# A change to a kernel

A Trainium2 kernel in raw Bass. Each change is traced through the code before it is run; then its result is given, and at the end why.

## The inputs

From the reference program:

~~~python
D_MODEL = 1024
BATCH = 1
SEQ = 256
DEPTH = 2
CTX_LEN = 256
GRID_W = 64
GLA_HEADS = 4
GLA_DK = 64
GLA_DV = 128
GLA_KW = GLA_HEADS * GLA_DK
GLA_VW = GLA_HEADS * GLA_DV
DECAY_RANK = 16
GATE_NORMALIZER = 16.0
CHUNK = 64
CONV_CH = D_MODEL - GLA_VW
CONV_K = 3
MIX_W = GLA_VW + CONV_CH
PROJ_SIZES = (GLA_KW, GLA_KW, GLA_VW, GLA_VW, DECAY_RANK, DECAY_RANK, CONV_CH, CONV_CH, CONV_CH)
PROJ_W = sum(PROJ_SIZES)
D_FF = 2816
N_EXPERTS = 8
TOP_K = 2
D_FF_EXPERT = 3584
N_DENSE = (DEPTH + 1) // 2
N_MOE = DEPTH // 2
EPS = 1e-6
kernel_name = "hybrid_gla_shortconv_moe_dit"
_drawn_inputs = setup_inputs
def setup_inputs(seed: int = 0) -> dict:
    key = jax.random.key(seed)
    ks = iter(jax.random.split(key, 32))
    nrm = lambda shape, scale: jax.random.normal(next(ks), shape, jnp.float32) * scale
    gain = lambda shape: 1.0 + nrm(shape, 0.02)
    d = D_MODEL
    return {
        "x": nrm((BATCH, SEQ, d), 1.0),
        "c": nrm((BATCH, d), 1.0),
        "ctx": nrm((BATCH, CTX_LEN, d), 1.0),
        "c_ctx": nrm((d,), 1.0),
        "w_mod": nrm((DEPTH, d, 6 * d), d ** -0.5),
        "b_mod": nrm((DEPTH, 6 * d), 0.02),
        "g_mix_pre": gain((DEPTH, d)),
        "g_mix_post": gain((DEPTH, d)),
        "w_in": nrm((DEPTH, d, PROJ_W), d ** -0.5),
        "w_decay": nrm((DEPTH, 2, DECAY_RANK, GLA_KW), DECAY_RANK ** -0.5),
        "b_decay": nrm((DEPTH, 2, GLA_KW), 0.5),
        "gla_norm": gain((DEPTH, GLA_DV)),
        "conv_w": nrm((DEPTH, CONV_K, CONV_CH), CONV_K ** -0.5),
        "w_out": nrm((DEPTH, MIX_W, d), MIX_W ** -0.5),
        "g_ffn_pre": gain((DEPTH, d)),
        "g_ffn_post": gain((DEPTH, d)),
        "w1": nrm((N_DENSE, d, D_FF), d ** -0.5),
        "w3": nrm((N_DENSE, d, D_FF), d ** -0.5),
        "w2": nrm((N_DENSE, D_FF, d), D_FF ** -0.5),
        "w_router": nrm((N_MOE, d, N_EXPERTS), d ** -0.5),
        "e_w1": nrm((N_MOE, N_EXPERTS, d, D_FF_EXPERT), d ** -0.5),
        "e_w3": nrm((N_MOE, N_EXPERTS, d, D_FF_EXPERT), d ** -0.5),
        "e_w2": nrm((N_MOE, N_EXPERTS, D_FF_EXPERT, d), D_FF_EXPERT ** -0.5),
    }
def setup_inputs(seed=0):
    import zlib
    import numpy as np
    out = dict(_drawn_inputs(seed))
    spreads = {}
    factors = {'gla_norm': 4.047}
    for name, (base, spread) in spreads.items():
        noise = np.random.default_rng([zlib.crc32(name.encode()), seed]).standard_normal(out[name].shape)
        drawn = base * np.exp(spread * noise) if base else spread * noise
        out[name] = __import__('jax').numpy.asarray(drawn.astype(out[name].dtype))
    for name, factor in factors.items():
        out[name] = (out[name] * factor).astype(out[name].dtype)
    return out
~~~

## The kernel

This version passes the check below. Parts that the changes do not touch are left out, as marked.

~~~python
from contextlib import ExitStack
from itertools import islice
import numpy as np
import concourse.bass as bass
from concourse import mybir
F32 = mybir.dt.float32
BF16 = mybir.dt.bfloat16
F32R = mybir.dt.float32r
I32 = mybir.dt.int32
U8 = mybir.dt.uint8
ALU = mybir.AluOpType
ACT = mybir.ActivationFunctionType
# ... lines 13 to 16 left out
KD = D // P
CTX, SEQ = 256, 256
TOK = CTX + SEQ
TT = SEQ // P
DEPTH = 2
HEADS, DK, DV = 4, 64, 128
RT = HEADS * DK // P
RANK = 16
CHUNK = 64
NCH = TOK // CHUNK
NG = TOK // P
GATE_NORM = 16.0
EPS = 1e-6
DFF = 2816
JF = DFF // P
NE = 8
DFE = 3584
JE = DFE // P
LEVELS = [32, 16, 8, 4, 2, 1]
COL = {"qk": 0, "v": 512, "g": 1024, "a": 1536, "B": 1568, "C": 2080, "h": 2592}
BM, GMP, GMO, GFP, GFO, BD, GN, CW, CC, CX = 0, 48, 56, 64, 72, 80, 84, 85, 97, 105
VROWS = 113
MODS = {"start": ((0, 0), (0, 1), (0, 2), (0, 3)), "keys": ((0, 4), (0, 5)), "added": ((0, 6), (0, 7)),
        "states": ((0, 8), (0, 9)), "outputs": ((0, 10), (0, 11), (1, 0)), "residual": ((1, 1), (1, 2)),
        "entry": ((1, 3),), "second": ((1, 4), (1, 5)), "entry1": ((1, 6),), "keys1": ((1, 7), (1, 8)),
        "states1": ((1, 9),), "last": ((1, 10), (1, 11))}
SLOTS = 4
CHUNKW = KD * 512
IN_AT = SLOTS * CHUNKW
HIGH_AT = IN_AT + KD * TOK
ROWS_AT = HIGH_AT + 3 * KD * P
RINGW = ROWS_AT + 1024
UNITS = 2 * JF
PAIRS = KD // 2
IN_UNITS = []
for L_ in range(DEPTH):
    IN_UNITS += [("qk", L_, p) for p in range(PAIRS)] + [("v", L_, p) for p in range(PAIRS)]
    IN_UNITS += [("g", L_, m) for m in range(4)] + [(w, L_, i) for i in range(4) for w in "ChB"]
    IN_UNITS += [("y", L_, m) for m in range(KD)]
PAIR_UNITS = [unit for unit in IN_UNITS if unit[0] in ("qk", "v") and unit[2] < PAIRS - 1]
IN_AT_UNIT = {unit: u for u, unit in enumerate(IN_UNITS)}
BLK = 512
# ... lines 59 to 65 stand in the diff
ROUNDS = [2 * KD // (4 // len(blocks)) for blocks in SPANS]
def gate_up(s):
    return [("gu", s, i) for i in range(ROUNDS[s])]
def downs(s):
    return [("dn", b, i) for b in SPANS[s] for i in range(2)]
ORDER = sum([gate_up(s) + (downs(s - 1) if s else []) for s in range(NS)], []) + downs(NS - 1)
PLACE = {piece: n for n, piece in enumerate(ORDER)}
PER = len(ORDER)
HIGHS = 3
STEPS = 2 * NB
SUMS = [(t, half) for half in range(2) for t in range(2)]
def big_step(b, t):
    blocks = SPANS[b // 2]
    return 4 * (b // 2) + t * len(blocks) + b % 2
gates_end = [("gu", s, ROUNDS[s] - 2) for s in range(NS)]
ups_end = [("gu", s, ROUNDS[s] - 1) for s in range(NS)]
turns_at = {("gu", s, ROUNDS[s] // 2 - 1): SPANS[s - 1] for s in range(1, NS)}
turns_at["dn", NB - 3, 1] = SPANS[NS - 1]
def lay_out(nc, eng, tag, count_of, few, few_end, mid, big, rest):
    root = nc.cur_bb
    chosen = count_of(eng, 0)
    eng.br_cond(chosen < FEW + 1, f"{tag}_few0", f"{tag}_wide0")
    nc.switch_bb(f"{tag}_wide0", parent=root)
    eng.br_cond(chosen < P + 1, f"{tag}_mid0", f"{tag}_big0")
    for e in range(NE):
        if e:
            nc.switch_bb(f"{tag}_to_mid{e}", parent=root)
            few_end(e - 1)
            eng.br(f"{tag}_mid{e}")
        nc.switch_bb(f"{tag}_mid{e}", parent=root)
        narrow_next = eng.mark_branch_hint_location() if e + 1 < NE else None
        mid(e)
        eng.br(f"{tag}_done{e}")
        done = nc.switch_bb(f"{tag}_done{e}", parent=root)
        if e + 1 < NE:
            chosen = count_of(eng, e + 1)
            eng.br_cond(chosen < FEW + 1, f"{tag}_few{e + 1}", f"{tag}_wide{e + 1}").branch_hint(narrow_next)
            wide = nc.switch_bb(f"{tag}_wide{e + 1}", parent=done)
            eng.br_cond(chosen < P + 1, f"{tag}_over{e + 1}", f"{tag}_big{e + 1}")
            nc.switch_bb(f"{tag}_over{e + 1}", parent=wide)
            eng.br(f"{tag}_mid{e + 1}")
# ... lines 107 to 134 left out
def plan():
# ... lines 136 to 142 left out
    def mods(place, banks=None):
        at = [0]
        def nxt():
            at[0] += 1
            return rot() if banks is None else banks[(at[0] - 1) % len(banks)]
        chunks = MODS[place]
        for n, ch in enumerate(chunks):
            use(("mrow", *ch), nxt(), ("mod", *ch))
            if n:
                use(("mcol", *chunks[n - 1]), nxt())
        use(("mcol", *chunks[-1]), nxt())
# ... lines 154 to 157 left out
    for n, ch in enumerate(start):
        use(("mrow", *ch), rot(), ("mod", *ch))
        if n:
            use(("mcol", *start[n - 1]), rot())
        if n == 2:
            use(("ssq", 0), 4)
    use(("mcol", *start[-1]), rot())
    for L in range(DEPTH):
# ... lines 166 to 237 left out
def hybrid_backbone(nc, x, c, ctx_in, c_ctx, w_mod, b_mod, g_mix_pre, g_mix_post, w_in, w_decay, b_decay, gla_norm,
# ... lines 239 to 260 left out
    for ch in chunk_order:
        i = min(range(SLOTS), key=lambda s: -1 if last_chunk[s] is None else chunk_last[last_chunk[s]])
# ... lines 263 to 266 left out
    with ExitStack() as stack:
# ... lines 268 to 275 left out
        ring, ring_r = sb_twice("ring", [P, RINGW])
        xT = sb("xT", [P, KD, TOK])
        hT, x_low = sb_twice("hT", [P, KD, TOK])
# ... lines 279 to 283 left out
        norms, norms_r = sb_twice("norms", [P, 6, TOK])
        sq, rs, tmp = norms[:, 0:2, :], norms[:, 2:4, :], norms[:, 4:6, :]
# ... lines 286 to 290 left out
        vecs = sb("vecs", [P, DEPTH, VROWS])
        modv = sb("modv", [P, DEPTH, 6, KD, 2])
# ... lines 293 to 303 left out
        def part(at, *dims, of=work):
            n = int(np.prod(dims))
            a = of[:, at:at + n]
# ... lines 307 to 309 left out
                a = a.rearrange("p (a b c) -> p a b c", a=dims[0], b=dims[1])
            if len(dims) == 4:
                a = a.rearrange("p (a b c d) -> p a b c d", a=dims[0], b=dims[1], c=dims[2])
            return a
        in_high = part(IN_AT, KD, TOK, of=ring_r)
        in_w_high = part(HIGH_AT, 3, KD * P, of=ring_r)
        mrow = ring[:, ROWS_AT:ROWS_AT + 512]
        wdec = ring[:, ROWS_AT + 512:ROWS_AT + 1024].rearrange("p (l n) -> p l n", l=DEPTH)
        qT = part(0, RT, TOK)
        kT = part(1024, RT, TOK)
        vtok = part(2048, NG, HEADS * DV)
        la = part(4096, 2, RT, TOK)
        kdt = part(4096, 2, NG, HEADS * DK)
        cum = part(6144, 2, RT, TOK)
        lvl = part(8192, 2, 2, RT, TOK)
        att = part(12288, 4, 4, P)
        a2 = work[:, 12288:12288 + 2 * TOK].rearrange("p (a b) -> p a b", a=2)
        states = hT[:, :, :].rearrange("p a b -> p (a b)").rearrange("p (d c r v) -> p d c r v", d=2, c=NCH, r=RT)
        ffh = part(0, JF, TOK)
        w_high = part(0, 3, KD, P, of=work_r)
        w2_parts = [part(at_, 3, 512, of=of) for of, at_ in ((ring_r, HIGH_AT), (ring_r, HIGH_AT + 1536), (work_r, 0),
                                                             (work_r, 1536))]
        w2_high, ff_high, ff_low = [[words[:, n, :] for words in w2_parts] for n in range(3)]
        def unit_high(u):
            return in_w_high[:, u - 3].rearrange("p (k n) -> p k n", k=KD) if 3 <= u < 6 else w_high[:, u % 3]
        htok = part(0, TT, D)
        xsel = part(2048, KD, P)
        xsel_high = part(0, KD, P, of=work_r)
        xsel_low = part(1024, KD, P, of=work_r)
        xsel2 = part(JF * TOK + 1024, KD, P)
        yslot = part(5120, 2, D)
        swt = part(7168, 2, SEQ)
        swt_up = part(7680, SEQ)
        swt2 = part(7936, SEQ)
        selg = part(8192, 2, TT, 256)
        selw = part(9216, 2, TT, 256)
        yacc = part(3072, TT, D)
        gate_diag, gate_rows = xT[:, :, 0:P], xT[:, :, P:2 * P]
        esg = part(10240, 2, BLK)
        slotno = part(13312, 256)
        before = part(13568, P)
# ... lines 351 to 363 stand in the diff
        xrow = mixT[:, :, :].rearrange("p a b -> p (a b)").rearrange("p (t d) -> p t d", t=NG)
        iota_i = work[:, 1024:1024 + P].bitcast(I32)
        iota_j = work[:, 1152:1152 + P].bitcast(I32)
        ixor = work[:, 1280:1280 + P].bitcast(I32)
        iota_t = work[:, 1408:1408 + TOK].bitcast(I32)
        iota_r = work[:, 1920:1921].bitcast(I32)
        itmp = work[:, 2048:2048 + P]
        iota_s = work[:, 12288:12288 + 256].bitcast(I32)
        iota_b = work[:, 12544:12544 + P].bitcast(I32)
        iota_e = work[:, 12672:12672 + NE * NE].bitcast(I32)
        osb = hT[:, :, :].rearrange("p a b -> p (a b)").rearrange("p (t d) -> p t d", t=NG)
        def slot(name, of=ring):
            i = slot_of[name]
            return of[:, i * CHUNKW:(i + 1) * CHUNKW]
        tile_ready = sem("tile_ready")
        mod_order = [name[1:] for name, _, _ in uses if name[0] == "mrow"]
        drained = [sem(f"bank{i}_drained") for i in range(8)]
        chunk_in = [sem(f"chunk_in{i}") for i in range(SLOTS)]
        rows_in = sem("rows_in")
        consts_in = [sem(f"consts_in{i}") for i in range(DEPTH)]
        router_in = sem("router_in")
        wdec_in = sem("wdec_in")
        vrow_clear = sem("vrow_clear")
        iota_done = sem("iota_done")
        consts_done = sem("consts_done")
        csil_ready = sem("csil_ready")
        sq_ready = sem("sq_ready")
        sq_used = sem("sq_used")
        rs_ready = sem("inverse_rms_ready")
        scaled = sem("scaled")
        mod_ready = sem("mod_ready")
        h_ready = sem("h_ready")
        high_row = sem("high_row")
        res_ready = sem("res_ready")
        lnz_ready = sem("lnz_ready")
        cum_ready = sem("cum_ready")
        diff_ready = sem("diff_ready")
        decay_ready = sem("decay_ready")
        level_ready = sem("level_ready")
        state_diff = sem("state_diff")
        state_exp = sem("state_exp")
# ... lines 405 to 422 left out
        sums_clear = sem("sums_clear")
        piece_in = [sem(f"piece_in{i}") for i in range(ESLOTS)]
        piece_free = [sem(f"piece_free{i}") for i in range(ESLOTS)]
# ... lines 426 to 479 left out
        def wait_tile(eng, name):
            eng.wait_ge(tile_ready, tile_at[name] + 1)
        def wait_drained(eng, name):
            eng.wait_ge(drained[bank_of[name]], nth_of[name] + 1)
        def drains(ins, name):
            ins.then_inc(drained[bank_of[name]], 1)
        def bank(name):
            return ps[bank_of[name]]
        def first_col(L):
            return 0 if L == 0 else CTX
        def unit_weights(u, of=ring):
            j = u // 2
            w = slot(("ff", j // 2), of).rearrange("p (w k n) -> p w k n", w=2, k=KD)
            return w[:, u % 2, :, (j % 2) * P:(j % 2 + 1) * P]
        def unit_tile(u):
            return ("ffu" if u % 2 else "ffg", u // 2)
        def in_chunk(u):
            kind, L, i = IN_UNITS[u]
            return ("wo", L, i // 4) if kind == "y" else (kind, L)
        def in_words(u, of=ring):
            kind, L, i = IN_UNITS[u]
            ch = in_chunk(u)
            w = slot(ch, of).rearrange("p (k n) -> p k n", k=KD)
            if kind in ("qk", "v"):
                return w[:, 2 * i:2 * i + 2, :]
            return w[:, :, (i % 4) * P:(i % 4 + 1) * P]
        def in_high_words(u):
            k, n = in_words(u).shape[1:]
            return in_w_high[:, u % 3, 0:k * n].rearrange("p (k n) -> p k n", k=k)
        def wait_used(eng, u):
            kind, L, i = IN_UNITS[u]
            if IN_UNITS[u] in PAIR_UNITS:
                eng.wait_ge(pair_used, PAIR_UNITS.index(IN_UNITS[u]) + 1)
            elif kind == "qk":
                wait_tile(eng, ("k", L, RT - 1))
            elif kind == "v":
                wait_tile(eng, ("v", L, NG - 1))
            else:
                wait_tile(eng, (kind, L, i))
        def wait_step_used(eng, d):
            if d % JF == JF - 1:
                wait_tile(eng, ("y2", 4 * (d // JF) + 3))
            else:
                eng.wait_ge(w2_used, d - d // JF + 1)
        def piece(e, key):
            at_ = e * PER + PLACE[key]
# ... lines 526 to 531 stand in the diff
            eng.wait_ge(piece_in[s], 16 * (turn_ + 1))
        free_count = [0] * ESLOTS
        freed_by = {}
        for e_ in range(NE):
            for key_ in ORDER:
                s_ = piece(e_, key_)[0]
                kind_, n_, i_ = key_
                if kind_ == "gu" and i_ == ROUNDS[n_] - 2:
                    freed_by[e_, key_] = (egate_ready, e_ * STEPS + 2 * SPANS[n_][-1] + 2)
                elif kind_ == "gu" and i_ == ROUNDS[n_] - 1:
                    freed_by[e_, key_] = (gu_ready, e_ * STEPS + 2 * SPANS[n_][-1] + 2)
                elif key_ == ("dn", NB - 1, 1):
                    freed_by[e_, key_] = (y_ready, STEPS * (e_ + 1))
                else:
                    free_count[s_] += 1
                    freed_by[e_, key_] = (piece_free[s_], free_count[s_])
        def frees(ins, e, key):
            if freed_by[e, key][0] is piece_free[piece(e, key)[0]]:
                ins.then_inc(piece_free[piece(e, key)[0]], 1)
        def wait_free(eng, at_):
            eng.wait_ge(*freed_by[at_ // PER, ORDER[at_ % PER]])
        def gate_bank(b):
            return ps[2 + b % 2]
        def up_bank(b):
            return ps[3] if len(SPANS[b // 2]) == 1 else ps[6 + b] if b < 2 else ps[4 + b % 2]
        def narrow_bank(b):
            return ps[(4 if b // 2 == 1 else 2) + b % 2]
        def rows(w, a, n):
            return w[:, a:a + n].rearrange("(k p) n -> p k n", p=P)
        def expert_rows(w, expert, r0, tiles, a, n):
            return w[0, expert, r0:r0 + tiles * P, a:a + n].rearrange("e (k p) n -> p (e k) n", p=P)
        def count_of(eng, e):
            if e == 0:
                return eng.value_load(cnt_i[0:1, 0:1], min_val=0, max_val=SEQ)
            if e == 1:
                eng.wait_ge(order_ready, 1)
            return eng.value_load(queue_i[0:1, 0, e:e + 1], min_val=0, max_val=SEQ)
        @block.sync
        def _(sp):
            for t in range(NG):
                src = ctx_in[0] if t < 2 else x[0]
                sp.dma_start(xrow[:, t, :], src[(t % 2) * P:(t % 2 + 1) * P, :]).then_inc(rows_in, 16)
            for ch in chunk_order:
                before_ = chunk_before[ch]
                if before_ is not None and before_[0] == "w2" and before_[2] < 2:
                    sp.wait_ge(w2_used, before_[1] * (JF - 1) + 8 * (before_[2] + 1))
                elif before_ is not None:
                    sp.wait_ge(tile_ready, chunk_last[before_] + 1)
                kind = ch[0]
                dst = slot(ch)
                full = chunk_in[slot_of[ch]]
                d3 = dst.rearrange("p (k n) -> p k n", k=KD)
                if kind == "mod":
                    sp.dma_start(d3, rows(w_mod[ch[1]], 512 * ch[2], 512)).then_inc(full, 16)
                elif kind == "a":
                    sp.dma_start(d3[:, :, 0:2 * RANK], rows(w_in[ch[1]], COL["a"], 2 * RANK)).then_inc(full, 16)
                elif kind in COL:
                    sp.dma_start(d3, rows(w_in[ch[1]], COL[kind], 512)).then_inc(full, 16)
                elif kind == "wo":
                    sp.dma_start(d3, rows(w_out[ch[1]], 512 * ch[2], 512)).then_inc(full, 16)
                elif kind == "ff":
                    d4 = dst.rearrange("p (w k n) -> p w k n", w=2, k=KD)
                    sp.dma_start(d4[:, 0], rows(w1[0], 256 * ch[1], 256)).then_inc(full, 16)
                    sp.dma_start(d4[:, 1], rows(w3[0], 256 * ch[1], 256)).then_inc(full, 16)
                else:
                    k0 = 8 * ch[2]
                    nk = min(8, JF - k0)
                    src = rows(w2[0][k0 * P:(k0 + nk) * P], 512 * ch[1], 512)
                    sp.dma_start(d3[:, 0:nk], src).then_inc(full, 16)
            for e in range(NE):
                expert = slice(0, 1)
                if e:
                    sp.wait_ge(order_ready, 1)
                    expert = bass.ds(sp.value_load(queue_i[0:1, 1, e:e + 1], min_val=0, max_val=NE - 1), 1)
                for key in ORDER:
                    s, turn_ = piece(e, key)
# ... lines 608 to 614 stand in the diff
                    kind, n, i = key
                    if kind == "gu":
                        tiles = 4 // len(SPANS[n])
                        width = PIECE // tiles
                        w = e_w3 if i % 2 else e_w1
                        src = expert_rows(w, expert, (i // 2) * tiles * P, tiles, 2 * BLK * n, width)
                        sp.dma_start(dst.rearrange("p (k n) -> p k n", k=tiles), src).then_inc(piece_in[s], 16)
                    else:
                        r0 = n * BLK + i * 2 * P
                        src = e_w2[0, expert, r0:r0 + 2 * P, :].rearrange("e (p k) n -> p (e k n)", k=2)
                        sp.dma_start(dst, src).then_inc(piece_in[s], 16)
            for i in range(4):
                wait_drained(sp, ("out", i))
                sp.dma_start(out[0, (i // 2) * P:(i // 2 + 1) * P, (i % 2) * 512:(i % 2 + 1) * 512],
                             osb[:, i // 2, (i % 2) * 512:(i % 2 + 1) * 512]).then_inc(stored, 16)
            sp.wait_ge(stored, 64)
        @block.gpsimd
        def _(pool):
            pool.memset(vrow, 0.0).then_inc(vrow_clear, 1)
            pool.iota(iota_i, pattern=[[1, P]], base=0, channel_multiplier=0).then_inc(iota_done, 1)
            pool.iota(iota_j, pattern=[[0, P]], base=0, channel_multiplier=1).then_inc(iota_done, 1)
            pool.iota(iota_t, pattern=[[0, NCH], [1, CHUNK]], base=0, channel_multiplier=0).then_inc(iota_done, 1)
            pool.iota(iota_r, pattern=[[1, 1]], base=0, channel_multiplier=1).then_inc(iota_done, 1)
            wait_drained(pool, ("y", DEPTH - 1, 0))
            pool.iota(iota_s, pattern=[[1, 256]], base=0, channel_multiplier=0).then_inc(iota2_done, 1)
# ... lines 640 to 647 stand in the diff
            def begin(name, ahead=0):
                assert tile_at[name] == at[0] + ahead, name
                if nth_of[name]:
                    pe.wait_ge(drained[bank_of[name]], nth_of[name])
                return bank(name)
            def end(ins):
                ins.then_inc(tile_ready, 1)
                at[0] += 1
            def weights(ch, **dims):
                pe.wait_ge(chunk_in[slot_of[ch]], chunk_value[ch])
                if not dims:
                    dims = {"k": KD}
                names = " ".join(dims)
                return slot(ch).rearrange(f"p ({names} n) -> p {names} n", **dims)
            nsq = [0]
            def add_square(name, k, tiles, n):
                if k == 0 and nth_of[name]:
                    pe.wait_ge(drained[bank_of[name]], nth_of[name])
                pe.wait_ge(sq_ready, nsq[0] + 1)
                ins = pe.matmul(bank(name)[:, 0:n], ones[:], sq[:, nsq[0] % 2, 0:n],
                                start=(k == 0), stop=(k == tiles - 1))
                if k < tiles - 1:
                    ins.then_inc(sq_used, 1)
                else:
                    assert tile_at[name] == at[0], name
                    end(ins)
                nsq[0] += 1
            def last_square(name, n):
                acc = begin(name)
                pe.wait_ge(sq_used, squares_used[name] + KD - 1)
                pe.matmul(acc[:, 0:n], ones[:], tmp[:, 0, 0:n], start=True, stop=False)
                nsq[0] += KD
                pe.wait_ge(sq_ready, nsq[0])
                end(pe.matmul(acc[:, 0:n], ones[:], sq[:, (nsq[0] - 1) % 2, 0:n], start=False, stop=True))
            def added_squares(name, added, n):
                pe.wait_ge(drained[bank_of[name]], nth_of[name])
                pe.wait_ge(sq_used, squares_used[name] + added)
                pe.matmul(bank(name)[:, 0:n], ones[:], tmp[:, 0, 0:n], start=True, stop=False)
                nsq[0] += added
                for k in range(added, KD):
                    add_square(name, k, KD, n)
            def square_sum(name, tiles, n):
# ... lines 690 to 700 left out
            def mod_cols(layer, i):
                acc = begin(("mcol", layer, i))
# ... lines 703 to 713 left out
            def in_unit(unit):
                u = IN_AT_UNIT[unit]
                pe.wait_ge(in_split, u + 1)
                return in_high_words(u), in_words(u, ring_r)
# ... lines 718 to 761 left out
            for L in range(DEPTH):
# ... lines 763 to 780 left out
                for x_ in (in_high, x_low):
                    for kk in range(2):
                        for g in range(4):
                            k = 4 * kk + g
                            ins = pe.matmul(acc[2 * RANK * g:2 * RANK * (g + 1), :], w[:, k, 0:2 * RANK],
                                            x_[:, k, :].bitcast(F32), start=(kk == 0 and x_ is in_high),
                                            stop=(kk == 1 and x_ is x_low), skip_group_check=True)
                end(ins)
                wait_drained(pe, ("a", L))
                pe.wait_ge(wdec_in, 16 * 4 * DEPTH)
# ... lines 791 to 917 left out
                if L == 0:
# ... lines 919 to 922 left out
                    for k in range(KD):
                        tiles = [(accs[u][:], 0, w_high[:, u, k, :], unit_weights(u, ring_r)[:, k, :]) for u in first]
                        row_products(KD + k, tiles, x_high[:, k, :], x_low[:, k, :], k == 0, k == KD - 1)
                    for u in range(len(first), UNITS):
                        acc = begin(unit_tile(u))
                        pe.wait_ge(w_split, u + 1)
                        high, low = unit_high(u), unit_weights(u, ring_r)
# ... lines 930 to 933 left out
                    for half in range(2):
# ... lines 935 to 939 left out
                        for i in range(3):
                            w = slot(("w2", half, i), ring_r).rearrange("p (k n) -> p k n", k=KD)
# ... lines 942 to 963 left out
            for k in range(KD):
                pe.wait_ge(h_ready, 3 * KD + k + 1)
                for t in range(TT):
                    ins = pe.matmul(acc[:, t * NE:(t + 1) * NE], hT[:, k, CTX + t * P:CTX + (t + 1) * P], wr[:, k, :],
                                    start=(k == 0 and t == 0), stop=(k == KD - 1), skip_group_check=True)
            end(ins)
            for i in range(4):
                acc = begin(("ht", i))
                for j in range(4):
                    k = 4 * (i % 2) + j
                    o = CTX + (i // 2) * P
                    ins = pe.transpose(acc[:, j * P:(j + 1) * P], hT[:, k, o:o + P], ident[:])
# ... lines 976 to 1018 left out
            def few(e):
# ... lines 1020 to 1023 left out
                def hidden(s, part_):
# ... lines 1025 to 1029 left out
                    for i in range(part_ * half, (part_ + 1) * half, 2):
# ... lines 1031 to 1033 left out
                        for kk in range(tiles):
                            k = (i // 2) * tiles + kk
                            for n, b in enumerate(blocks):
                                at_ = (kk * len(blocks) + n) * BLK
                                for w in range(2):
                                    ins = pe.matmul(narrow_bank(b)[H * w:H * w + H, :], x[:, k, 0:H],
                                                    piece_words(e, pair[w])[:, at_:at_ + BLK],
# ... lines 1041 to 1045 left out
                def turn(b):
# ... lines 1047 to 1049 left out
                    for q in range(2):
                        ins = pe.transpose(ps[6 + b % 2][:, q * P:(q + 1) * P],
                                           hid[:, b % 2, 0:2 * P].rearrange("p (c q) -> p q c", q=2)[:, q], ident[:])
                    ins.then_inc(turn_ready, 2)
                def down(b, parts=(0, 1)):
                    pe.wait_ge(eh_ready, e * STEPS + 2 * b + 2)
                    for i in parts:
                        key = ("dn", b, i)
                        wait_piece(pe, e, key)
                        for jj in range(2):
                            j = 2 * i + jj
                            for half in range(2):
                                o = jj * D + half * BLK
                                ins = pe.matmul(ps[0][H * half:H * half + H, :],
                                                eh[:, b % 2, ((j % 2) * 2 + j // 2) * H:][:, 0:H],
                                                piece_words(e, key)[:, o:o + BLK],
# ... lines 1066 to 1095 left out
            def mid(e):
                pe.sem_inc(extra_ready, 3)
                def piece_product(key, outs, high, low, first, last, parts=(range(4),)):
                    n = e * PER + PLACE[key]
                    w_high_ = highs[n % HIGHS]
                    w_low_ = piece_words(e, key, ring_r)
                    for part_ in parts:
                        pe.wait_ge(high_ready, n + 1)
                        for q in part_:
                            cols = slice(q * BLK, (q + 1) * BLK)
# ... lines 1106 to 1109 left out
                        if part_ is parts[-1]:
                            ins.then_inc(high_used, 1)
                        pe.wait_ge(low_ready, n + 1)
                        for q in part_:
                            ins = pe.matmul(outs[q], high[q], w_low_[:, q * BLK:(q + 1) * BLK], start=False,
# ... lines 1115 to 1136 left out
                def turn(b):
# ... lines 1138 to 1140 left out
                    for j in range(4):
                        ins = pe.transpose(ps[6 + b % 2][:, j * P:(j + 1) * P], every_second(hid[:, b % 2, :], j),
                                           ident[:])
                    ins.then_inc(turn_ready, 2)
                def down(b):
                    pe.wait_ge(eh_ready, e * STEPS + 2 * b + 2)
                    pe.wait_ge(eh_low_ready, e * STEPS + 2 * b + 2)
                    for i in range(2):
                        js = [2 * i + q // 2 for q in range(4)]
                        ins = piece_product(("dn", b, i), [ps[q % 2][:] for q in range(4)],
                                            [eh_high[:, b % 2, j * P:(j + 1) * P] for j in js],
                                            [eh_low[:, b % 2, j * P:(j + 1) * P] for j in js],
# ... lines 1153 to 1178 left out
            def big(e):
# ... lines 1180 to 1197 left out
                def down(s):
                    for b in SPANS[s]:
                        for t in range(2):
# ... lines 1201 to 1203 left out
                            for i in range(2):
                                key = ("dn", b, i)
                                wait_piece(pe, e, key)
                                for jj in range(2):
                                    j = 2 * i + jj
                                    for half in range(2):
                                        o = jj * D + half * BLK
                                        ins = pe.matmul(ps[half][:], big_eh[:, 2 * t + b % 2, j * P:(j + 1) * P],
                                                        piece_words(e, key)[:, o:o + BLK],
# ... lines 1213 to 1216 left out
                def turn(s):
                    for t in range(2):
                        for b in SPANS[s]:
                            pe.wait_ge(hid_ready, e * STEPS + big_step(b, t) + 1)
                            pe.wait_ge(eh_ready, e * STEPS + big_step(b, t))
                            for j in range(4):
                                ins = pe.transpose(ps[6 + b % 2][:, j * P:(j + 1) * P],
                                                   every_second(big_hid[:, 2 * t + b % 2, :], j), ident[:])
                            ins.then_inc(turn_ready, 1)
                for s in range(NS):
                    nb = len(SPANS[s])
                    tiles = 4 // nb
                    for t in range(2):
# ... lines 1230 to 1232 left out
                        for i in range(ROUNDS[s]):
                            key = ("gu", s, i)
                            wait_piece(pe, e, key)
                            for q in range(4):
                                k = (i // 2) * tiles + q // nb
                                acc = ps[2 + 2 * (i % 2) + q % nb]
                                ins = pe.matmul(acc[:], x[:, k, :], piece_words(e, key)[:, q * BLK:(q + 1) * BLK],
# ... lines 1240 to 1269 left out
        def _(act):
# ... lines 1271 to 1294 left out
            def square(src, n):
# ... lines 1296 to 1298 left out
                act.activation(sq[:, i % 2, 0:n], src, ACT.Square).then_inc(sq_ready, 1)
# ... lines 1300 to 1312 left out
            def modulate(norm, layer, s, c0, high=None):
                scale, shift = modv[:, layer, s + 1], modv[:, layer, s]
                halves = [(1, slice(CTX, TOK))] if c0 else [(0, slice(0, CTX)), (1, slice(CTX, TOK))]
                for k in range(KD):
# ... lines 1317 to 1319 left out
                    if high is not None:
                        for w, cols in halves:
                            ins = act.activation(high[:, k, cols], hT[:, k, cols], ACT.Identity,
                                                 scale=scale[:, k, w:w + 1], bias=shift[:, k, w:w + 1])
                        ins.then_inc(high_row, 1)
                    for w, cols in halves:
                        ins = act.activation(hT[:, k, cols], hT[:, k, cols], ACT.Identity,
# ... lines 1327 to 1334 left out
            def gated(name, m, layer, s, c0):
                gate = modv[:, layer, s, m]
                src = bank(name)
                if c0 == 0:
                    act.activation(hT[:, m, 0:CTX], src[:, 0:CTX], ACT.Identity, scale=gate[:, 0:1])
                drains(act.activation(hT[:, m, CTX:], src[:, CTX - c0:TOK - c0], ACT.Identity, scale=gate[:, 1:2]), name)
# ... lines 1341 to 1349 left out
            def take_rows(*chunks):
                for layer, i in chunks:
                    wait_tile(act, ("mrow", layer, i))
                    if (layer, i) != (0, 0):
                        wait_tile(act, ("mcol", *mod_order[mod_order.index((layer, i)) - 1]))
# ... lines 1355 to 1367 left out
            for L in range(DEPTH):
# ... lines 1369 to 1378 left out
                if L == 0:
                    for layer in range(DEPTH):
# ... lines 1381 to 1503 left out
            def few(e):
# ... lines 1505 to 1507 left out
                for blocks in SPANS:
# ... lines 1509 to 1513 left out
                    for b in blocks:
                        act.wait_ge(turn_ready, e * STEPS + 2 * b + 2)
                        act.copy(eh[:, b % 2, 0:256], ps[6 + b % 2][:, 0:256]).then_inc(eh_ready, 2)
# ... lines 1517 to 1519 left out
            def mid(e):
# ... lines 1521 to 1533 left out
                def turned(b):
                    act.wait_ge(turn_ready, e * STEPS + 2 * b + 2)
                    act.copy(eh_high[:, b % 2, :], ps[6 + b % 2][:]).then_inc(eh_ready, 2)
# ... lines 1537 to 1549 left out
            def big(e):
                act.sem_inc(high_ready, PER)
                take_gather(e, xsel)
                for blocks in SPANS:
# ... lines 1554 to 1559 left out
                    for t in range(2):
                        for b in blocks:
                            act.wait_ge(turn_ready, e * STEPS + big_step(b, t) + 1)
                            act.copy(big_eh[:, 2 * t + b % 2, :], ps[6 + b % 2][:]).then_inc(eh_ready, 1)
# ... lines 1564 to 1578 left out
        def _(dve):
# ... lines 1580 to 1585 left out
            def wait_step(n=None):
                dve.wait_ge(vstep, steps[0] if n is None else n)
# ... lines 1588 to 1620 left out
            def split_unit(u):
# ... lines 1622 to 1629 left out
                low_part(unit_weights(u, ring_r), unit_weights(u), unit_high(u).bitcast(F32)).then_inc(w_split, 1)
            def split_step(d):
# ... lines 1632 to 1634 left out
                w_low = slot(ch, ring_r).rearrange("p (k n) -> p k n", k=KD)[:, k % 8, :]
# ... lines 1636 to 1647 left out
            def split_in(*units):
                for unit in units:
# ... lines 1650 to 1656 left out
                    low_part(in_words(u, ring_r), in_words(u), in_high_words(u).bitcast(F32)).then_inc(in_split, 1)
            def output_low(*tiles):
                for m in tiles:
                    u = IN_AT_UNIT["y", 1, m]
                    dve.wait_ge(y1_high, m + 1)
                    low_part(in_words(u, ring_r), in_words(u), in_high_words(u).bitcast(F32)).then_inc(in_split, 1)
# ... lines 1663 to 1666 left out
            def low_row(norm, k, low, high):
                dve.wait_ge(h_ready, KD * norm + k + 1)
                low_part(low[:, k, :], hT[:, k, :], high[:, k, :].bitcast(F32)).then_inc(x_split, 1)
# ... lines 1670 to 1675 left out
            def normalise(norm, c0, split=None, between=()):
                r = inverse(TOK - c0)
                for k in range(KD):
                    divide(hT[:, k, c0:], xT[:, k, c0:], r)
# ... lines 1680 to 1686 left out
            def add_branch(post, names, c0):
                r = inverse(TOK - c0)
                def scale(k):
                    wait_drained(dve, names(k))
                    divide(hT[:, k, c0:], hT[:, k, c0:], r)
                scale(0)
                for k in range(KD):
# ... lines 1694 to 1696 left out
                    dve.tensor_tensor(xT[:, k, c0:], xT[:, k, c0:], hT[:, k, c0:], ALU.add).then_inc(res_ready, 1)
            def add_one_square(name, k, n):
# ... lines 1699 to 1701 left out
                if k == 0:
                    ins = dve.tensor_copy(acc, sq[:, i % 2, 0:n])
                else:
                    dve.wait_ge(sq_used, squares_used[name] + k)
                    ins = dve.tensor_tensor(acc, acc, sq[:, i % 2, 0:n], ALU.add)
# ... lines 1707 to 1711 left out
            def take_mods(*chunks):
                for layer, i in chunks:
                    name = ("mcol", layer, i)
# ... lines 1715 to 1724 left out
                    if gain is None:
# ... lines 1726 to 1737 left out
            for k in range(3):
                divide(hT[:, k, :], xT[:, k, :], r)
            take_mods(*MODS["start"][2:4])
            for p in range(PAIRS):
                split_in(("qk", 0, p))
                for k in (2 * p, 2 * p + 1):
                    low_row(0, k, x_low, in_high)
                    if k + 3 < KD:
                        divide(hT[:, k + 3, :], xT[:, k + 3, :], r)
            split_in(("v", 0, 0), ("v", 0, 1))
            for L in range(DEPTH):
# ... lines 1749 to 1865 left out
                for d in range(2):
                    order = list(range(NCH)) if d == 0 else list(range(3, -1, -1)) + list(range(NCH - 1, 3, -1))
                    seen = set()
                    for at_, ch in enumerate(order):
# ... lines 1870 to 1877 left out
                        for r in range(RT):
                            add = acc[:, (2 * j + r) * DV:(2 * j + r + 1) * DV]
                            if nxt is None:
# ... lines 1881 to 1940 left out
                if L:
                    dve.wait_ge(mod_ready, 12 * DEPTH)
# ... lines 1943 to 1973 left out
            lg = small[:, 12:14, :]
            drains(dve.tensor_copy(lg, bank(("lg",))[:, 0:TT * NE].rearrange("p (t e) -> p t e", t=TT)), ("lg",))
            wait_drained(dve, ("lg",))
            top = small[:, 11, 0:TT]
            step(dve.tensor_reduce(top, lg, AX_X, ALU.max))
            wait_step()
            dve.tensor_scalar(small[:, 2, :], lg[:, 0, :], top[:, 0:1], None, ALU.subtract).then_inc(logits_in, 1)
            dve.tensor_scalar(small[:, 3, :], lg[:, 1, :], top[:, 1:2], None, ALU.subtract).then_inc(logits_in, 1)
            sel = small[:, 0:2, :]
            mine = lg.unsqueeze(3).broadcast_to([P, TT, NE, NE])
            other = lg.unsqueeze(2).broadcast_to([P, TT, NE, NE])
            tie4 = tie.rearrange("p (e j) -> p e j", e=NE).unsqueeze(1).broadcast_to([P, TT, NE, NE])
            larger = rank_words[:, 0].rearrange("p t (e j) -> p t e j", e=NE)
            equal = rank_words[:, 1].rearrange("p t (e j) -> p t e j", e=NE)
            step(dve.tensor_tensor(larger, other, mine, ALU.is_gt))
            step(dve.tensor_tensor(equal, other, mine, ALU.is_equal))
            wait_step()
            step(dve.tensor_tensor(equal, equal, tie4, ALU.mult))
            wait_step()
            step(dve.tensor_tensor(larger, larger, equal, ALU.add))
            wait_step()
            step(dve.tensor_reduce(small[:, 8:10, :], larger, AX_X, ALU.add))
            wait_step()
            dve.tensor_scalar(sel, small[:, 8:10, :], 1.5, None, ALU.is_lt).then_inc(sel_counted, 1)
            dve.wait_ge(sel_counted, 1)
            share = small[:, 6:8, :]
            dve.wait_ge(ex_ready, 1)
            step(dve.tensor_tensor(share, small[:, 4:6, :], sel, ALU.mult))
            wait_step()
            total = small[:, 11, 2:2 + TT]
            step(dve.tensor_reduce(total, share, AX_X, ALU.add))
            wait_step()
            step(dve.reciprocal(total, total))
            wait_step()
            for t in range(TT):
                step(dve.tensor_scalar(share[:, t, :], share[:, t, :], total[:, t:t + 1], None, ALU.mult))
            place = small[:, 8:10, :]
            wait_tile(dve, ("pos",))
            acc = bank(("pos",))
            step(dve.scalar_tensor_tensor(out=place, in0=acc[:, 0:TT * NE].rearrange("p (t e) -> p t e", t=TT),
                                          scalar=1.0, in1=sel, op0=ALU.add, op1=ALU.mult))
            drains(dve.tensor_copy(cnt_i[:], acc[:, 2 * NE:3 * NE]), ("pos",))
# ... lines 2016 to 2022 stand in the diff
                if e >= 2:
                    dve.wait_ge(sum_done, 4 * (e - 1))
                for t in range(TT):
                    one_hot = (small[:, 2:4, :] if e else place)[:, t, e:e + 1]
                    part_of = (small[:, 4:6, :] if e else share)[:, t, e:e + 1]
                    dve.tensor_scalar(selg[:, e % 2, t, :], slotno, one_hot, None,
                                      ALU.is_equal).then_inc(sel_ready, 1)
                    dve.tensor_scalar(selw[:, e % 2, t, :], slotno, one_hot, part_of,
                                      ALU.is_equal, ALU.mult).then_inc(sel_ready, 1)
            def arrange():
                R = NE - 1
                counts, ids = small[:, 10, :], slotno[:, 0:NE]
                rank, up, spot = small[:, 15, 1:NE], small[:, 12, 1:NE], small[:, 13, 1:NE]
                words = yslot[:, 0, 0:7 * R * R].rearrange("p (k a b) -> p k a b", k=7, a=R)
                more, same, here = words[:, 0], words[:, 1], words[:, 2]
                def by_row(a):
                    return a.unsqueeze(2).broadcast_to([P, R, R])
                def by_column(a):
                    return a.unsqueeze(1).broadcast_to([P, R, R])
                step(dve.tensor_copy(counts, cnt_i[:]))
                wait_step()
                step(dve.tensor_tensor(more, by_row(counts[:, 1:NE]), by_column(counts[:, 1:NE]), ALU.is_gt))
                step(dve.tensor_tensor(same, by_row(counts[:, 1:NE]), by_column(counts[:, 1:NE]), ALU.is_equal))
                wait_step()
                step(dve.tensor_tensor(same, same, tie.rearrange("p (e j) -> p e j", e=NE)[:, 1:NE, 1:NE], ALU.mult))
                wait_step()
                step(dve.tensor_tensor(more, more, same, ALU.add))
                wait_step()
                step(dve.tensor_reduce(rank, more, AX_X, ALU.add))
                wait_step()
                step(dve.tensor_scalar(up, rank, 2.0, 1.0, ALU.mult, ALU.add))
                step(dve.tensor_scalar(spot, rank, -2.0, float(2 * R), ALU.mult, ALU.add))
                wait_step()
                step(dve.tensor_tensor(spot, spot, up, ALU.min))
                wait_step()
                step(dve.tensor_tensor(here, by_row(ids[:, 1:NE]), by_column(spot), ALU.is_equal))
                wait_step()
                taken = [(counts[:, 1:NE], small[:, 12, 1:NE]), (ids[:, 1:NE], small[:, 13, 1:NE])]
                taken += [(place[:, t, 1:NE], small[:, 2 + t, 1:NE]) for t in range(TT)]
                taken += [(share[:, t, 1:NE], small[:, 4 + t, 1:NE]) for t in range(TT)]
                for k, (src, _) in enumerate(taken):
                    step(dve.tensor_tensor(words[:, (0, 1, 3, 4, 5, 6)[k]], here,
# ... lines 2065 to 2086 left out
            def few(e):
# ... lines 2088 to 2094 left out
                for b in range(NB):
# ... lines 2096 to 2098 left out
                    for q in range(2):
                        cols = slice(q * 256, (q + 1) * 256)
                        dve.tensor_tensor(hid[H * q:H * q + H, b % 2, 0:256], esg[H:2 * H, b % 2, cols],
# ... lines 2102 to 2112 left out
            def mid(e):
                dve.sem_inc(extra_done, 3)
                def split(n):
                    if n < PER:
                        at_ = e * PER + n
                        dve.wait_ge(high_ready, at_ + 1)
                        low_part(piece_words(e, ORDER[n], ring_r), piece_words(e, ORDER[n]),
                                 highs[at_ % HIGHS].bitcast(F32)).then_inc(low_ready, 1)
                def gate(b):
# ... lines 2122 to 2125 left out
                    dve.tensor_tensor(hid[:, b % 2, :], esg[:, b % 2, :], up_bank(b)[:],
                                      ALU.mult).then_inc(hid_ready, 2)
                def turned(b):
                    dve.wait_ge(eh_ready, e * STEPS + 2 * b + 2)
                    low_part(eh_low[:, b % 2, :], ps[6 + b % 2][:],
                             eh_high[:, b % 2, :].bitcast(F32)).then_inc(eh_low_ready, 2)
# ... lines 2132 to 2152 left out
            def big(e):
# ... lines 2154 to 2177 left out
                for s, blocks in enumerate(SPANS):
                    for t in range(2):
                        for b in blocks:
# ... lines 2181 to 2184 left out
                            dve.tensor_tensor(big_hid[:, 2 * t + b % 2, :], esg[:, b % 2, :], up[:],
# ... lines 2186 to 2238 left out
~~~

## The check

Each version is built for the chip and then run in the instruction-level simulator with its race detector on. The run must end, and the outputs must be finite and agree with the reference within bounds. A version can fail by a data race, a semaphore race, a deadlock, NaN or inf, wrong values, a read of memory that it has not written, or a refusal by the build. The simulator fills memory that was never written with NaN and refuses most reads of bytes that still belong to an earlier tile.

## Change 1, to the kernel above

~~~diff
--- before.py
+++ after.py
@@ -59,7 +59,7 @@
 NB = DFE // BLK
 PIECES = 6
 PIECE = 4 * BLK
-ESLOTS = RINGW // PIECE
+ESLOTS = RINGW // PIECE + 1
 FEW = 64
 SPANS = [[b for b in (2 * s, 2 * s + 1) if b < NB] for s in range((NB + 1) // 2)]
 NS = len(SPANS)
@@ -351,13 +351,14 @@
         tie = part(13696, NE * NE)
         rank_words = part(13760, 2, TT, NE * NE)
         spare_words = mixT[:, :, :].rearrange("p a b -> p (a b)")
-        hid = spare_words[:, 0:2 * BLK].rearrange("p (a n) -> p a n", a=2)
-        eh = spare_words[:, 2 * BLK:4 * BLK].rearrange("p (a n) -> p a n", a=2)
-        big_hid = spare_words[:, 0:4 * BLK].rearrange("p (a n) -> p a n", a=4)
-        big_eh = spare_words[:, 4 * BLK:8 * BLK].rearrange("p (a n) -> p a n", a=4)
+        hid = sq
+        eh = spare_words[:, PIECE:PIECE + 2 * BLK].rearrange("p (a n) -> p a n", a=2)
+        big_words = hT[:, :, :].rearrange("p a b -> p (a b)")
+        big_hid = big_words[:, 0:4 * BLK].rearrange("p (a n) -> p a n", a=4)
+        big_eh = big_words[:, 4 * BLK:8 * BLK].rearrange("p (a n) -> p a n", a=4)
         rounded_words = x_high[:, :, :].rearrange("p a b -> p (a b)")
-        eh_high = rounded_words[:, 2 * BLK:4 * BLK].rearrange("p (a n) -> p a n", a=2)
-        eh_low = rounded_words[:, 4 * BLK:6 * BLK].rearrange("p (a n) -> p a n", a=2)
+        eh_high = rounded_words[:, PIECE:PIECE + 2 * BLK].rearrange("p (a n) -> p a n", a=2)
+        eh_low = rounded_words[:, PIECE + 2 * BLK:PIECE + 4 * BLK].rearrange("p (a n) -> p a n", a=2)
         highs = [x_low[:, 0:4, :].rearrange("p a b -> p (a b)"), x_low[:, 4:8, :].rearrange("p a b -> p (a b)"),
                  norms_r[:, 2:6, :].rearrange("p a b -> p (a b)")]
         vrow = part(13824, DEPTH, P)
@@ -526,6 +527,8 @@
             return at_ % ESLOTS, at_ // ESLOTS
         def piece_words(e, key, of=ring):
             s = piece(e, key)[0]
+            if s == ESLOTS - 1:
+                return (rounded_words if of is ring_r else spare_words)[:, 0:PIECE]
             return of[:, s * PIECE:(s + 1) * PIECE]
         def wait_piece(eng, e, key):
             s, turn_ = piece(e, key)
@@ -608,7 +611,7 @@
                     if turn_ == 0 and s < 2 * SLOTS:
                         sp.wait_ge(tile_ready, chunk_last[last_chunk[s // 2]] + 1)
                     elif turn_ == 0:
-                        wait_tile(sp, ("mcol", 1, 11) if s == ESLOTS - 1 else ("y", 1, KD - 1))
+                        wait_tile(sp, ("mcol", 1, 11) if s == ESLOTS - 2 else ("y", 1, KD - 1))
                     else:
                         wait_free(sp, e * PER + PLACE[key] - ESLOTS)
                     dst = piece_words(e, key)
@@ -640,8 +643,6 @@
             pool.iota(iota_b, pattern=[[1, P]], base=0, channel_multiplier=-1).then_inc(iota2_done, 1)
             pool.iota(iota_e, pattern=[[1, NE], [-1, NE]], base=0, channel_multiplier=0).then_inc(iota2_done, 1)
             pool.memset(yacc, 0.0).then_inc(sums_clear, 1)
-            wait_drained(pool, ("y", DEPTH - 1, KD - 1))
-            pool.memset(hid, 0.0).then_inc(sums_clear, 1)
         @block.tensor
         def _(pe):
             at = [0]
@@ -2016,7 +2017,7 @@
             wait_step()
             step(dve.tensor_scalar(place, place, 1.0, None, ALU.subtract))
             wait_step()
-            dve.wait_ge(sums_clear, 2)
+            dve.wait_ge(sums_clear, 1)
             wait_drained(dve, ("pos",))
             dve.tensor_copy(small[:, 14, 2:3], ones[:, 0:1]).then_inc(route_ready, 1)
             def select(e):
~~~

### Trace

1. Hunks in order.
   - `ESLOTS = RINGW // PIECE + 1`: slot count, modulus and distance in `piece` and `wait_free`, and the length of the `piece_in` and `piece_free` lists.
   - Aliases: `hid` moves from mixT to `sq` (norms rows 0:2). `eh`, `eh_high` and `eh_low` move up inside mixT / `x_high`. `big_hid` and `big_eh` move to hT.
   - `piece_words`: the last slot becomes words 0:PIECE of `spare_words` or `rounded_words`.
   - SP: the first-turn wait on `("mcol", 1, 11)` is now for `ESLOTS - 2`.
   - Pool: the memset of `hid` and its wait go away.
   - DVE: `sums_clear` 2 becomes 1.

2. Sizes. CHUNKW = 8*512 = 4096 and IN_AT = 16384. HIGH_AT = 20480, ROWS_AT = 23552 and RINGW = 24576. PIECE = 2048, so the ring holds 12 slots and ESLOTS = 13. Slot 11 is words 22528..24575; slot 12 would leave the ring, but `if s == ESLOTS - 1:` redirects it. mixT, seen through `xrow` as 4 x 1024, has 4096 words. Slot 12 takes 0..2047, `eh` 2048..3071, `eh_high` 2048..3071 and `eh_low` 3072..4095. All fit without touching slot 12. No SBUF tensor is added.

3. Legality of slot 12. The DMA target is a [P, 2048] slice, so `dst.rearrange("p (k n) -> p k n", k=tiles)` works as it does for a ring slot. `mid` reads `piece_words(e, key, ring_r)`, which gives `rounded_words`; `eh_high[...].bitcast(F32)` shows that this view has the rounded type. `low_part` writes the ring_r view and the matmul reads the same view, so the name is consistent. `few` and `big` read the plain view that the DMA writes.

4. Ring schedule. NB = 7, SPANS = [0,1],[2,3],[4,5],[6], ROUNDS = 8, 8, 8, 4. PER = 28 + 14 = 42, for 336 pieces in all. Piece 12 of expert 0 is `("gu", 1, 4)`, slot 12, turn 0. Piece 13 is slot 0, turn 1, and waits for piece 0's free. Piece 25 is slot 12, turn 1, and waits for piece 12. The last, 335, is slot 10, turn 25, and waits for 322, which is expert 7, ORDER[28]. `freed_by` rebuilds its counts from `piece`, and `frees` uses the same map. Could two pieces of one slot free in the wrong order? The second cannot be loaded before the first's free, so consumption follows the count. One slot more gives the loader more lead, so no new cycle appears.

5. First fill of slots 11 and 12. Slot 11 keeps its `("mcol", 1, 11)` wait because `ESLOTS - 2` = 11. Slot 12 goes to `("y", 1, KD - 1)`. Does that tile cover mixT's old readers? The layer-1 output products are the phase that consumes the mixed rows, and `tile_ready` is attached to the last matmul. The Trainium skill states that matmuls complete in program order, so earlier reads have finished. The printed `x_high` product is under `if L == 0:`, earlier still. The removed memset also treated mixT as free after that tile. No printed later reader of the low half of mixT remains.

6. `hid = sq`. norms has 6 rows of TOK = 512 words, so `sq` is [P, 2, 512], the shape `hid` had. `highs[2]` is rows 2:6 and does not overlap. Is the removed zero needed? In `mid`, DVE writes `hid[:, b % 2, :]` on all partitions before the transpose. In `few`, it writes `hid[H * q:H * q + H, b % 2, 0:256]` for q = 0, 1 and PE reads `hid[:, b % 2, 0:2 * P]`, the same 256 columns. If H is 64, as FEW = 64 suggests, both halves cover 128 partitions; H's definition is left out. The squares of earlier norms have in any case filled `sq` with finite words.

7. Could an old square still be read when DVE first writes `hid`? The products of `sq` precede the router and the gate products on PE, and DVE consumes an up bank produced later. PE completion order closes it. At the far end, could a final square overwrite `hid` before a transpose reads it? ACT itself waits `act.wait_ge(turn_ready, e * STEPS + 2 * b + 2)` for each block, or the per-step form in `big`. After expert 7's last turn, every read of `hid` is therefore done before ACT goes on.

8. `sums_clear`. Pool now increments it once, after `yacc`, and DVE waits for 1. The removed drained-wait protected only the removed memset. The count matches and no second increment can meet the wait.

9. `big_hid` and `big_eh` in hT: 2048 + 2048 words fill its 4096 exactly. The `("ht", i)` transposes and router products read hT before any expert step on PE, so that old content is finished. In `big` alone the order is sound: DVE writes `big_hid` after an up tile, PE transposes it, ACT writes `big_eh` after `turn_ready`, and PE reads it in `down`.

10. hT is also `x_low`, so `highs[0]` is `big_hid` and `highs[1]` is `big_eh`. For mid followed by big, DVE writes follow later gate and up products, and ACT writes follow a later turn; PE order covers the highs' readers. For big followed by mid, 42 % 3 = 0, so piece 0 of the mid expert goes to `highs[0]`. ACT has already waited for all turns, so `big_hid` is done with. Piece 1 goes to `highs[1]`, over `big_eh` words that the last `down` (b = 6, t = 0, 1: 2048..2559 and 3072..3583) may still read.

11. What holds ACT there? A mid expert's ACT opening, the end of ACT's `big`, the gather's place on PE, and where `big` increments `high_used` are left out. An increment at the start of `big` alone would not protect `big_eh`; a wait on the last y or a gather issued after it would. The printed lines neither close nor prove this. It matters only if an expert gets more than 128 of 256 tokens and a mid expert follows it; the mean is 2*256/8 = 64 tokens.

12. `eh` in `few` and `eh_high` in `mid` shared the same words as each other before the move and still do. `eh_low` moves above them. ACT's writers wait on `turn_ready` for that step, which PE raises after its earlier `down` reads of the preceding experts, and DVE's write of `eh_low` waits on `eh_ready`, which ACT raises behind that wait, so crossing between few and mid stays ordered.

13. Weighing. The piece map, the sizes, the first-fill waits, the shared `sq` and the reduced count all close. The riskiest access is `highs[1]` over `big_eh` on a big-to-mid change; it is possible, not shown, and conditional on routing. The riskiest new access on every run is the slot-12 DMA into mixT, closed by `wait_tile(sp, ... ("y", 1, KD - 1))`. The forecast is a pass, with a data race as the leading alternative.

Verdict before the run: it passes the check (chance of passing: 70 in 100).

### Result

The version passed the check. It also gave the right result on a Trainium2 chip.

## Why change 1 passed

A near version failed with a data race:

~~~text
RaceCondition: Single-core race (core 0)
WRITE(norms) without proper synchronization with prior op WRITE(norms) which is Pool instruction #15, but this WRITE is only synchronized with Pool instructions through #10.
Prior Instruction I-1673 :  PL Memset wait:S[bank1_drained]>=44 out=[dt.float32@norms_set:[[3072, 128], [1, 1024]]] mode=Const constant=0  update:S[sums_clear]++1
Current Instruction I-20102 : ACT Activation wait:S[sq_used]>=42 out=[dt.float32@norms_set:[[3072, 128], [1, 256]]] in=[dt.float32@xT_set+256:[[4096, 128], [1, 256]], 0, 1, 0] func=ActivationFunctionType.Square  update:S[sq_ready]++1
~~~

From that version to this one:

~~~diff
--- before.py
+++ after.py
@@ -644,6 +644,4 @@
             pool.iota(iota_e, pattern=[[1, NE], [-1, NE]], base=0, channel_multiplier=0).then_inc(iota2_done, 1)
             pool.memset(yacc, 0.0).then_inc(sums_clear, 1)
-            wait_drained(pool, ("y", DEPTH - 1, KD - 1))
-            pool.memset(hid, 0.0).then_inc(sums_clear, 1)
         @block.tensor
         def _(pe):
@@ -2020,5 +2018,5 @@
             step(dve.tensor_scalar(place, place, 1.0, None, ALU.subtract))
             wait_step()
-            dve.wait_ge(sums_clear, 2)
+            dve.wait_ge(sums_clear, 1)
             wait_drained(dve, ("pos",))
             dve.tensor_copy(small[:, 14, 2:3], ones[:, 0:1]).then_inc(route_ready, 1)
~~~

The place that breaks most easily is `hid = sq`. The change moves `hid` onto rows 0:2 of `norms`, which ACT's `square` writes with `act.activation(sq[:, i % 2, 0:n], src, ACT.Square)`. A Pool memset of `hid` would then write the same bytes as ACT.

The near version kept that memset. Its message names the pair: the Pool Memset I-1673 on `norms_set`, counted on `sums_clear`, and the ACT Square I-20102, which writes the first 256 words of that tensor. ACT was synchronized with Pool only through instruction #10, while the memset is #15. The printed wait for the memset, `dve.wait_ge(sums_clear, 2)`, is on DVE, and the message shows that no chain from it had reached ACT's square.

This version removes the memset and its drained-wait, and lowers the DVE wait to 1, which the `yacc` memset alone meets. With no Pool write of `norms` left in the printed code, the pair is gone. In the kernel before the change, `hid` was in `spare_words` (mixT), so the memset and the squares were in different tensors.

The zeros are not needed for the values read: `mid` writes all of `hid[:, b % 2, :]`, and `few` writes the 256 columns that PE transposes, if `H` is 64. The rule, that two engines' writes to the same bytes need an order, comes from the message.

The trace in hindsight. The forecast was right. Step 6 found why the removed zeros are not needed, and step 8 matched the `sums_clear` count; neither said that keeping the memset would race with ACT's squares on `norms`. Step 6 rested on the unprinted value of `H`, and steps 5 and 7 partly on left-out readers and ACT lines. Steps 10 and 11 left open the reuse of `big_eh` words by `highs[1]`. The pass shows no fault for the tested inputs; whether a big expert followed by a mid one occurred is not shown, so that doubt is not settled for other routings. Step 13 ranked the slot-12 load as riskiest on every run, while the near version broke at `norms`.

To carry over. When a buffer is aliased onto scratch that another engine writes, check every remaining initialising write of the buffer against that engine's next write, and when the initialiser is removed, lower its wait count and confirm that all words read are written first.
